# A change to a kernel

A Trainium2 kernel in raw Bass. Each change is traced through the code before it is run; then its result is given, and at the end why.

## The inputs

From the reference program:

~~~python
D_MODEL = 1024
BATCH = 1
SEQ = 256
DEPTH = 1
HEAD_DIM = 128
DSA_HEADS = 4
MOBA_HEADS = 4
IDX_HEADS = 8
IDX_DIM = 64
DSA_TOPK_MAX = 256
MOBA_BLOCK = 256
MOBA_TOPK = 3
D_FF = -(-8 * D_MODEL // 768) * 256
ROPE_THETA = 10000.0
EPS = 1e-6
NEG = -1e30
DSA_Q_BLOCK = 128
MOBA_Q_BLOCK = 32
DSA_W = DSA_HEADS * HEAD_DIM
MOBA_W = MOBA_HEADS * HEAD_DIM
IN_SIZES = (DSA_W, DSA_W, DSA_W, IDX_HEADS * IDX_DIM, IDX_DIM, IDX_HEADS,
            MOBA_W, MOBA_W, MOBA_W, D_MODEL, D_MODEL)
IN_W = sum(IN_SIZES)
N_MOD = 6
DEPTH_2 = 2
N_A_LAYERS = DEPTH_2 // 2
N_B_LAYERS = DEPTH_2 - N_A_LAYERS
D_FF_2 = 2816
CONV_WIDTH = 3
N_HEADS = 16
HEAD_DIM_2 = D_MODEL // N_HEADS
N_KV_GROUPS = 4
HEADS_PER_GROUP = N_HEADS // N_KV_GROUPS
CMP_BLOCK = 32
CMP_STRIDE = 16
CMP_HIDDEN = 4 * HEAD_DIM_2
SEL_BLOCK = 64
N_SELECT = 16
WINDOW = 512
N_BRANCH = 3
N_KV_SLOTS = 6
QUERY_CHUNK = 32
FORCE_SCORE = 1e9
MASK_SCORE = -1e30
_drawn_inputs = setup_inputs
def setup_inputs(seed=0):
    out = dict(first_inputs(seed))
    for name, value in second_inputs(seed + 1).items():
        if name != "x":
            out[name + "_2"] = value
    return out
def setup_inputs(seed=0):
    import zlib
    import numpy as np
    out = dict(_drawn_inputs(seed))
    spreads = {}
    factors = {'g_mix_norm': 3.996,
     'g_ffn_norm': 2.802,
     'g_q_dsa': 8.0,
     'g_k_dsa': 8.0,
     'g_q_moba': 8.0,
     'g_k_moba': 8.0,
     'ffn_norm_2': 4.331,
     'kv_norm_2': 8.0,
     'cmp_pos_2': 3.219,
     'cmp_b1_2': 61.434,
     'k_norm_2': 8.0,
     'q_norm_2': 8.0}
    for name, (base, spread) in spreads.items():
        noise = np.random.default_rng([zlib.crc32(name.encode()), seed]).standard_normal(out[name].shape)
        drawn = base * np.exp(spread * noise) if base else spread * noise
        out[name] = __import__('jax').numpy.asarray(drawn.astype(out[name].dtype))
    for name, factor in factors.items():
        out[name] = (out[name] * factor).astype(out[name].dtype)
    return out
~~~

## The kernel

This version passes the check below. Parts that the changes do not touch are left out, as marked.

~~~python
from contextlib import ExitStack
import numpy as np
import concourse.bass as bass
from concourse import mybir
ALU = mybir.AluOpType
ACT = mybir.ActivationFunctionType
F32 = mybir.dt.float32
F32R = mybir.dt.float32r
BF16 = mybir.dt.bfloat16
AX = mybir.AxisListType
P = 128
T = 256
TT = T // P
D = 1024
KT = D // P
FF = 2816
GC = 256
NJ = FF // GC
# ... lines 19 to 24 stand in the diff
TOPK = 64
NQ, DH, NG = 16, 64, 4
CB, CS = 32, 16
NC = (T - CB) // CS + 1
# ... lines 29 to 42 left out
        for tt in range(TT):
# ... lines 44 to 49 left out
    for tt in range(TT):
# ... lines 51 to 57 left out
def make_plan():
    plan, units = [], []
    def add(kind, **a):
        item = dict(a, kind=kind)
        plan.append(item)
        return item
    def lin(stage, chunk, parts, before_evac=()):
        for part in range(parts):
            add("lin", stage=stage, chunk=chunk, part=part, parts=parts, unit=len(units))
            units.append((stage, chunk, part))
        plan.extend(before_evac)
        add("evac", stage=stage, chunk=chunk)
    def tgroup(stage, n, **a):
        return [dict(a, kind="tp", stage=stage, g=g) for g in range(n)]
    def ffn(f, stage, norm, then=None, begun=False):
        body = add("ffn", f=f, stage=stage, norm=norm, unit=len(units) - (2 if begun else 0), begun=begun)
        for j in range(NJ + 1):
            if j < NJ and not (begun and j == 0):
                units.extend([(stage, j, 0), (stage, j, 1)])
            if j > 0:
                units.append((stage + "_d", j - 1, 0))
        for q in range(4):
            if q == 3 and then:
                plan.extend(tgroup("norm", 2, norm=then))
            add("dn", of=body, q=q)
# ... lines 83 to 90 left out
        add("gu", unit=u, sub=1)
    def lin_out(stage, then):
# ... lines 93 to 106 stand in the diff
        add("nq", pair=0)
# ... lines 108 to 130 left out
    def norm(n, plain):
        if plain:
            plan.extend(tgroup("norm", 4, norm=n))
            add("square")
        else:
            add("square")
            add("scale_x", norm=n)
            plan.extend(tgroup("normf", 4, norm=n))
    def attention(items):
        steps = []
        for i in range(len(items) + 2):
# ... lines 142 to 146 left out
            if i >= 2:
# ... lines 148 to 153 stand in the diff
            add("lin", stage=stage, chunk=chunk, part=number, parts=parts, unit=len(units), sub=q, subs=subs)
            if inside:
                plan.extend(inside[q])
        units.append((stage, chunk, number))
        for a in after:
            plan.extend(a)
        add("then split", unit=len(units) - 1)
    def evac(stage, chunk=0):
        return [dict(kind="evac", stage=stage, chunk=chunk)]
    def mod(m, half):
# ... lines 164 to 171 stand in the diff
        return [dict(kind="topk", tt=tt, piece=piece)]
    def spread(steps, parts):
# ... lines 174 to 232 stand in the diff
    for j in range(4):
# ... lines 234 to 252 left out
    plan.extend([dict(kind="tp", stage="kvt", g=g, c=2) for g in range(2)])
# ... lines 254 to 262 left out
    plan.append(dict(kind="tp", stage="hc", g=0, c=1))
    add("cmp", s=1)
    plan.append(dict(kind="tp", stage="kc", g=0))
# ... lines 266 to 274 left out
    full, s = [], 0
    def split(upto):
        nonlocal s
        while s <= upto and s < len(units):
# ... lines 279 to 286 stand in the diff
        full.append(item)
# ... lines 288 to 295 left out
    count = {}
# ... lines 297 to 314 stand in the diff
        elif k in ("lin", "evac"):
# ... lines 316 to 318 left out
        if k == "evac":
# ... lines 320 to 326 stand in the diff
            if st in ("qb", "kb", "qa", "ka", "qg") or (st == "kv" and item["chunk"]):
                item["nq"] = number("nq")
        if k == "cmp" and item["s"] == 0:
            item["nq"] = number("nq")
# ... lines 331 to 337 stand in the diff
                item["outputs"] = last_p[1] + 1
            if item["stage"] == "p":
                last_p = item["tg"], count.get("it tp", 0)
# ... lines 341 to 348 stand in the diff
            item["pairs_before"] = [count.get(f"pair{q}", 0) for q in range(2)]
        if k in ("qk", "sm", "pv") or (k == "tp" and item["stage"] == "p"):
            item["it"] = number("it " + k)
    find, made = {}, {}
    for item in full:
        k, st = item["kind"], item.get("stage")
# ... lines 355 to 370 left out
        if k == "mod":
# ... lines 372 to 385 stand in the diff
    gate_up = [rows(A["w_gate_up"][0])] + [rows(A["ffn_w_gate_up_2"][l, i]) for l in range(2) for i in range(2)]
# ... lines 387 to 390 left out
    def unit_source(u):
        stage, c, part = units[u]
        ks = slice(4 * part, 4 * part + 4)
        if stage in in_at:
            if stage == "ki":
                return w_in[:, :, in_at["ki"]:in_at["ki"] + ID + IH], KT * (ID + IH)
            at = in_at[stage] + 512 * c
            return w_in[:, ks, at:at + 512], UNIT
        if stage in plain:
# ... lines 400 to 415 left out
    with ExitStack() as ctx:
        def sb(name, shape, dt=F32):
            return ctx.enter_context(nc.sbuf_tensor(name, [P, *shape], dt))
        sems = {}
        def sem(name):
            if name not in sems:
                sems[name] = ctx.enter_context(nc.semaphore(name))
            return sems[name]
        raw = sb("raw_ring", [RING, UNIT])
# ... lines 425 to 437 left out
        cols1 = sb("cols1", [P])
        cols2 = sb("cols2", [56])
        c_act = sb("c_act", [KT, 32])
        modc = sb("modc", [2, 16])
        mod_s = sb("mod_s", [2, KT])
# ... lines 443 to 446 left out
        half = sb("half", [16])
# ... lines 448 to 482 left out
        sig = carve(TT, 2, D)
# ... lines 484 to 486 left out
        acc = carve(2, 512)
# ... lines 488 to 496 left out
        early = [v.rearrange("p (k n) -> p k n", k=4) for v in
                 (arena[:, at:at + UNIT] for at in early_at)]
        hf = pq
        rows1, rows2 = glu_s[:, 0, 0:P], glu_s[:, 0, P:2 * P]
# ... lines 501 to 516 left out
        hc = carve(256)
# ... lines 518 to 526 left out
        kc = carve(2, DH)
# ... lines 528 to 533 left out
        pc = carve(NQ, 32)
# ... lines 535 to 540 left out
        bank = [ctx.enter_context(nc.psum_tensor(f"bank{b}", [P, 512], F32)) for b in range(8)]
# ... lines 542 to 545 left out
        def wait_group(eng, tg):
            eng.wait_ge(sem(f"t_free{tg % 2}"), tg // 2 + 1)
# ... lines 548 to 550 left out
        def wait_pair(eng, pi):
            eng.wait_ge(sem(f"pair_free{pi % 2}"), pair_after[pi])
        def wait_product(eng, stage, chunk):
            eng.wait_ge(sem("unit_used"), find["unit", stage, chunk] + 1)
# ... lines 555 to 573 left out
            def step(self, ins):
                self(ins)
                self.wait()
# ... lines 577 to 580 left out
        def _(sp):
            def fill(slot, words, src):
                v, full = raw[:, slot, 0:words], sem(f"raw_full{slot}")
# ... lines 584 to 587 left out
                for half_ in range(2):
                    sp.dma_start(v[:, :, half_, :], src[:, :, half_, :]).then_inc(full, 16)
            sp.dma_start(const[:, 0:C_COSH], A["const"][:, 0:C_COSH]).then_inc(sem("const_full"), 16)
            sp.dma_start(rows2[0:8, :], A["c"].rearrange("a (r q) -> (a r) q", q=P)).then_inc(sem("c_full"), 16)
            sp.dma_start(rows2[8:56, :], A["b_mod"].rearrange("a (r q) -> (a r) q", q=P)).then_inc(sem("c_full"), 16)
            loops = {}
            for item in plan:
                if item["kind"] == "ffn":
# ... lines 596 to 603 stand in the diff
                    gu = gate_up[f].rearrange("p k (s n) -> p k s n", s=2)
                    with sp.Fori(0, turns) as i:
                        for h in range(2):
                            for q in range(3):
                                rr = r + 3 * h + q
# ... lines 609 to 634 stand in the diff
                    sp.wait_ge(sem(name), value)
                if raws[r][0] == "mod":
                    _, m, hf_ = raws[r]
                    src, words = w_mod[:, 4 * hf_:4 * hf_ + 4, 512 * m:512 * m + 512], UNIT
# ... lines 639 to 645 stand in the diff
            sp.wait_ge(sem("stored"), 16 * TT)
        @block.gpsimd
        def _(pool):
# ... lines 649 to 661 left out
            for item in plan:
# ... lines 663 to 683 left out
                if k == "lin" and item["stage"] == "kv" and item["chunk"] == 0 and item["part"] == 0 and item["sub"] == 0:
                    pool.wait_ge(sem("x_ready"), 4 * xu[5])
                    pool.dma_start(kgb[:, 0:3, :], A["k_norm_2"].rearrange("(o a) b -> o a b", o=1).to_broadcast([P, 3, DH])).then_inc(sem("small_full"), 16)
                    pool.dma_start(kgb[:, 3, :], A["q_norm_2"].to_broadcast([P, DH])).then_inc(sem("small_full"), 16)
                    pool.dma_start(w2, A["cmp_w2_2"].rearrange("s (k p) d -> p s k d", p=P)).then_inc(sem("small_full"), 16)
                    pool.dma_start(b1r[0:1], A["cmp_b1_2"].rearrange("(o s) n -> o s n", o=1)).then_inc(sem("small_full"), 16)
# ... lines 690 to 693 left out
        def _(act):
# ... lines 695 to 700 stand in the diff
                    act.wait_ge(sem("unit_used"), gate)
                words = unit_size(u)
                act.activation(w_hi[:, u % RING, 0:words], raw[:, r % RING, 0:words], ACT.Copy)\
                   .then_inc(sem("hi_ready"), 1)
            for item in plan:
# ... lines 706 to 727 left out
                if k in ("square", "xp") and after_norm:
                    u = after_norm.pop()
                    split(u, unit_raw[u], u - RING + 1)
# ... lines 731 to 737 stand in the diff
                    if st == "norm":
                        col = {2: 16, 3: 48, 4: 24, 5: 64, 6: 32, 7: 56, 8: 40}[item["norm"]]
                        for kk in range(2):
                            ins = act.activation(h_hi[:, 2 * g + kk, :], b[:, kk * T:(kk + 1) * T], ACT.Copy,
                                                 scale=cols1[:, col + 2 * g + kk:col + 2 * g + kk + 1])
# ... lines 743 to 750 stand in the diff
                                                 scale=mod_s[:, n, c:c + 1], bias=modc[:, n, c:c + 1])
# ... lines 752 to 755 left out
                           .then_inc(sem("hi_t"), 1)
# ... lines 757 to 763 stand in the diff
                    elif st == "qi":
                        act.activation(qi_t[:, 2 * g:2 * g + 2, :].rearrange("p a b -> p (a b)"), b[:, :], ACT.Copy)\
                           .then_inc(free, 1)
                    elif st == "ki":
                        act.activation(ki_t, b[:, 0:T], ACT.Copy).then_inc(free, 1)
# ... lines 769 to 864 left out
                            act.wait_ge(sem("t_done"), find["tg", "qn", (0, 1)] + 1)
# ... lines 866 to 881 left out
                        act.wait_ge(sem("t_done"), find["tg", "p", it - 2] + 1)
# ... lines 883 to 885 left out
                    act.wait_ge(sem("o_ready"), 2 * NH * TT)
# ... lines 887 to 902 left out
                        act.wait_ge(sem("t_done"), find["tg", "step", step - 2] + 1)
# ... lines 904 to 926 left out
                    act.wait_ge(sem("t_done"), item["tg"] + 1)
                    act.activation(v_t[:, 2 * item["j"]:2 * item["j"] + 2, 2:2 + T],
                                   bank[6 + item["tg"] % 2][:, :].rearrange("p (a t) -> p a t", a=2), ACT.Copy)\
                       .then_inc(sem(f"t_free{item['tg'] % 2}"), 1)
# ... lines 931 to 955 left out
                        act.wait_ge(sem("t_done"), tg + 1 + two(1))
# ... lines 957 to 972 left out
        def _(dve):
# ... lines 974 to 979 left out
                                  w_hi[:, u % RING, 0:words].bitcast(F32), ALU.subtract).then_inc(sem("raw_done"), 1)
# ... lines 981 to 992 left out
            def update(tt, nb, src, how):
# ... lines 994 to 998 left out
                else:
# ... lines 1000 to 1003 left out
                    tick.step(dve.tensor_tensor(tmp, src, g, ALU.mult))
# ... lines 1005 to 1010 stand in the diff
                    u = after_norm.pop()
# ... lines 1012 to 1017 left out
                    dve.tensor_copy(cols2[:, :], bank[4][:, P:P + 56]).then_inc(sem("cols_ready"), 1)
                    dve.wait_ge(sem("cols_ready"), 1)
# ... lines 1020 to 1027 stand in the diff
                    for tt in range(TT):
                        ins = dve.tensor_scalar(o1[:, tt, :], x[:, tt, :], rstd[:, tt:tt + 1], None, ALU.mult)
                        ins.then_inc(sem("xn_ready"), 1)
                if k == "tp":
# ... lines 1032 to 1037 stand in the diff
                        if which in (2, 5):
                            dve.tensor_copy(gt[:, which // 3, 512 * (g % 2):512 * (g % 2) + 512], b[:, :]).then_inc(free, 1)
                        else:
                            n, at = (0, which) if which < 2 else (1, which - 3)
                            at = 8 * at + 4 * (g % 2)
                            bc = 8 + 4 * g
                            dve.tensor_tensor(modc[:, n, at:at + 4], b[:, 0:4], cols2[:, bc:bc + 4], ALU.add).then_inc(free, 1)
# ... lines 1045 to 1064 left out
                        dve.wait_ge(sem("t_done"), tg + 1)
# ... lines 1066 to 1073 left out
                        dve.wait_ge(sem("t_done"), tg + 1)
                        dve.tensor_copy(pt_s[:, item["it"] % 2, 0:n], b[:, 0:n]).then_inc(free, 1)
                    if st == "pn" and item["c"] % 2:
                        dve.wait_ge(sem("t_done"), tg + 1)
# ... lines 1078 to 1090 left out
                if k == "evac":
                    st, c, pi = item["stage"], item["chunk"], item["pi"]
# ... lines 1093 to 1119 stand in the diff
                        if item["nq"] == 0:
                            dve.wait_ge(sem("gains_full"), 16 * 4)
                            dve.wait_ge(sem("tables_full"), 16)
# ... lines 1123 to 1136 left out
                        dve.wait_ge(sem("t_done"), find["tg", before, 1] + 1)
# ... lines 1138 to 1141 left out
                        if st[0] == "k":
                            for tt in range(TT):
                                rv = ro[:, tt, :].rearrange("p (h w) -> p h w", h=NH)
                                ins = dve.tensor_tensor(rv, rv, qr[:, tt, 0:NH].unsqueeze(2).to_broadcast([P, NH, HD]), ALU.mult)
# ... lines 1146 to 1151 stand in the diff
                    elif st == "ki":
                        wait_pair(dve, pi)
                        dve.wait_ge(sem("tables_full"), 16)
# ... lines 1155 to 1171 left out
                            dve.wait_ge(sem("t_done"), find["tg", "kvt", (1, 1)] + 1)
# ... lines 1173 to 1194 left out
                        dve.scalar_tensor_tensor(sc, rl[:, hh, 0:n], wi[:, item["tt"], h:h + 1], prev, ALU.mult, ALU.add)\
# ... lines 1196 to 1218 left out
                if k == "pv":
# ... lines 1220 to 1226 stand in the diff
                    tick(dve.tensor_copy(eye_h[:, :], ident))
# ... lines 1228 to 1230 left out
                    dve.tensor_scalar(rqp[:, :, :], rqn[:, :, :], -1.0, None, ALU.mult).then_inc(sem("nsa_ready"), 1)
# ... lines 1232 to 1284 left out
                        dve.wait_ge(sem("t_done"), find["tg", "pc", (0, 0)] + 1)
# ... lines 1286 to 1341 left out
                    def step(jb, i=None):
                        two = lambda a: 0 if i is None else a * 2 * i
                        def next_lo(q):
                            u = item["unit"] + (2 + 3 * (jb - 1) if jb else 0) + q + RING
                            if u >= len(units) or u < item["have"]:
                                return
                            lo_split(u, unit_raw[u], two)
                        next_lo(0)
                        for tt in range(TT):
                            dve.wait_ge(sem("sg_ready"), 2 * (item["gi"] + jb) + tt + 1 + two(2))
                            dve.scalar_tensor_tensor(glu_a[:, tt, :], bank[tt][:, GC:2 * GC], rstd[:, tt:tt + 1] if f else 1.0,
                                                     glu_s[:, tt, :], ALU.mult, ALU.mult).then_inc(sem("act_ready"), 1)
                        for q in [1, 2] if 0 < jb < NJ - 1 else [1]:
                            next_lo(q)
                        tg = item["tg"] + jb
                        dve.wait_ge(sem("hi_t"), item["hl"] + jb + 1 + two(1))
                        dve.tensor_tensor(f_lo[:, jb % 2, :, :].rearrange("p a b -> p (a b)"), bank[6 + tg % 2][:, :],
                                          f_hi[:, jb % 2, :, :].rearrange("p a b -> p (a b)").bitcast(F32), ALU.subtract)\
                           .then_inc(sem(f"t_free{tg % 2}"), 1)
# ... lines 1361 to 1384 left out
        def _(pe):
# ... lines 1386 to 1394 left out
                pe.wait_ge(sem("raw_done"), u + 1 + two(3))
# ... lines 1396 to 1416 left out
                ins.then_inc(sem("t_done"), 1)
            for item in plan:
# ... lines 1419 to 1424 left out
                    pe.wait_ge(sem("rows_full"), 16 * 7)
                    pe.transpose(bank[4][:, 0:P], rows1[:, :], ident).then_inc(sem("init_done"), 1)
                if k == "lin":
                    st, c, part, u, pi = item["stage"], item["chunk"], item["part"], item["unit"], item["pi"]
                    sub, subs = item.get("sub", 0), item.get("subs", 1)
                    pe.wait_ge(sem("raw_done"), u + 1)
# ... lines 1431 to 1436 left out
                    if st == "cm":
# ... lines 1438 to 1441 left out
                        for kk in range(8):
                            kt = 8 * part + kk
                            wv = [r_[:, u % RING, 256 * kk:256 * kk + 256] for r_ in (w_hi, w_lo)]
                            ins = three(b[0][0:60, 0:256], xp_hi[:, kt, :], xp_lo[:, kt, :], wv[0], wv[1], False, kt == 15)
# ... lines 1446 to 1452 stand in the diff
                        if "by_tt" not in item and q * subs // len(kts) != sub:
# ... lines 1454 to 1458 left out
                        wv = [r_[:, u % RING, n * q:n * q + n] for r_ in (w_hi, w_lo)]
# ... lines 1460 to 1466 left out
                    elif "by_tt" in item:
                        ins.then_inc(sem("half_done"), 1)
                if k == "tp":
# ... lines 1470 to 1472 left out
                    if "outputs" in item:
# ... lines 1474 to 1492 stand in the diff
                            pe.wait_ge(sem("b_row_full"), 16 * (i5 + 1))
# ... lines 1494 to 1499 left out
                    elif st in ("norm", "normf", "o", "merged"):
                        if st == "norm":
                            pe.wait_ge(sem("x_ready"), 4 * xu[item["norm"]] - (2 if g < 2 else 0))
                            src = x
                        elif st == "normf":
# ... lines 1505 to 1515 stand in the diff
                                at = (2 * g + kk) * P
                                ins = pe.transpose(b[:, kk * T + tt * P:kk * T + (tt + 1) * P], src[:, tt, at:at + P], ident)
                    elif st in ("qb", "kb", "qa", "ka", "qi"):
                        pe.wait_ge(sem("rope_done"), ("qi", "qb", "kb", "qa", "ka").index(st) + 1)
                        for kk in range(2):
                            for tt in range(TT):
                                at = (2 * g + kk) * P
# ... lines 1523 to 1527 left out
                    elif st == "cb":
                        wait_pair(pe, find["pi", "cb", g // 2])
                        for kk in range(2):
                            for tt in range(TT):
                                at = (2 * g + kk) * P
# ... lines 1533 to 1563 left out
                            pe.wait_ge(sem("o_ready"), item["it"] - 1)
# ... lines 1565 to 1571 left out
                    ins.then_inc(sem("t_done"), 1)
# ... lines 1573 to 1686 left out
                    def step(jb, i=None):
                        two = lambda a: 0 if i is None else a * 2 * i
                        u = item["unit"] + (2 + 3 * (jb - 1) if jb else 0)
                        need = item["need"] if jb == 0 else None
                        if jb or not item["begun"]:
                            glu_unit(u, 0, need, two).then_inc(sem("unit_used"), 1)
                        glu_unit(u + 1, 1, need, two).then_inc(sem("unit_used"), 1)
                        u += 2
                        if jb > 0:
                            tg = item["tg"] + jb - 1
                            pe.wait_ge(sem("raw_done"), u + 1 + two(3))
                            pe.wait_ge(sem(f"t_free{tg % 2}"), tg // 2 + 1 + (0 if i is None else i))
                            fb = (jb - 1) % 2
                            for kk in range(2):
                                for tt in range(TT):
                                    for nb in range(2):
                                        ins = down_product(u, fb, kk, nb, tt, jb == 1 and kk == 0, False)
                            ins.then_inc(sem("unit_used"), 1)
                        glu_transposes(item["tg"] + jb, item["gi"] + jb, two, 0 if i is None else i)
# ... lines 1706 to 1719 left out
                        pe.wait_ge(sem("raw_done"), u + 1)
# ... lines 1721 to 1745 left out
~~~

## The check

Each version is built for the chip and then run in the instruction-level simulator with its race detector on. The run must end, and the outputs must be finite and agree with the reference within bounds. A version can fail by a data race, a semaphore race, a deadlock, NaN or inf, wrong values, a read of memory that it has not written, or a refusal by the build. The simulator fills memory that was never written with NaN and refuses most reads of bytes that still belong to an earlier tile.

## Change 1, to the kernel above

~~~diff
--- before.py
+++ after.py
@@ -19,6 +19,7 @@
 UNIT = 2048
 RING = 3
 EARLY = 6
+EARLY_MODS = (2, 0, 3)
 HD = 128
 NH = 4
 IH, ID = 8, 64
@@ -93,14 +94,7 @@
         lin(stage, 0, 2)
         add("lin", stage=stage, chunk=1, part=0, parts=2, unit=len(units))
         units.append((stage, 1, 0))
-        u = len(units)
-        units.append((stage, 1, 1))
-        add("lin", stage=stage, chunk=1, part=1, parts=2, unit=u, sub=0, subs=2, by_tt=True)
-        add("evac", stage=stage, chunk=1, tt=0)
-        plan.extend(tgroup("norm", 2, norm=then))
-        add("lin", stage=stage, chunk=1, part=1, parts=2, unit=u, sub=1, subs=2, by_tt=True)
-        add("evac", stage=stage, chunk=1, tt=1)
-        add("then split", unit=u)
+        by_token_tile(stage, 1, 1, 2, between=tgroup("norm", 2, norm=then))
     def nsa_attention():
         pairs, unit = 2 * len(NSA_STEPS), 0
         add("nsa")
@@ -148,6 +142,15 @@
                 s.append(dict(items[i - 2], kind="pv"))
             steps.append(s)
         return steps
+    def by_token_tile(stage, chunk, number, parts, between=()):
+        u = len(units)
+        units.append((stage, chunk, number))
+        for tt in range(TT):
+            add("lin", stage=stage, chunk=chunk, part=number, parts=parts, unit=u, sub=tt, subs=TT, by_tt=True)
+            add("evac", stage=stage, chunk=chunk, tt=tt)
+            if tt == 0:
+                plan.extend(between)
+        add("then split", unit=u)
     def part(stage, chunk, number, parts, after=(), inside=()):
         subs = len(inside) if inside else 1
         for q in range(subs):
@@ -164,8 +167,10 @@
         return [dict(kind="mod", m=m, half=half)]
     def mod_load(m):
         return mod(m, 0) + mod(m, 1)
-    def mod_row(m):
-        return [dict(kind="tp", stage="mrow", g=m)]
+    def mod_row(m, half):
+        return [dict(kind="tp", stage="mrow", g=m, c=half)]
+    def mod_rows(m):
+        return mod_row(m, 0) + mod_row(m, 1)
     def mod_sum(m):
         return [dict(kind="tp", stage="mod", g=m)]
     def topk(tt, piece):
@@ -174,59 +179,67 @@
         n = 4 * parts
         quarters = [sum(steps[k * len(steps) // n:(k + 1) * len(steps) // n], []) for k in range(n)]
         return [quarters[4 * p_:4 * p_ + 4] for p_ in range(parts)]
-    index = [[[dict(kind="ix", tt=tt, pair=pr)] for pr in range(4)] for tt in range(TT)]
+    index = [[dict(kind="ix", tt=tt, pair=pr)] for tt in range(TT) for pr in range(4)]
     add("init")
-    plan.extend(mod_load(1) + mod_load(0) + mod_row(1) + mod_sum(1))
     add("square")
-    plan.extend(mod_load(2))
+    plan.extend(mod_load(2) + mod_load(0) + mod_rows(2) + mod_sum(2))
     add("scale_x", norm=0)
-    plan.extend(mod_load(3) + mod_row(0) + mod_sum(0) + mod_row(2) + mod_sum(2) + mod_row(3) + mod_sum(3))
-    add("mod_a", norm=0)
+    plan.extend(mod_rows(0) + mod_sum(0))
+    add("mod_a", norm=0, half=0)
+    plan.extend(tgroup("normf", 4, norm=0)[:2])
     add("then split", unit=-RING)
-    plan.extend(tgroup("normf", 2, norm=0))
-    add("then split", unit=1 - RING)
+    plan.extend(mod_load(3) + mod_load(1))
+    add("lin", stage="qi", chunk=0, part=0, parts=2, unit=0, sub=0, subs=1)
+    units.append(("qi", 0, 0))
+    plan.extend(mod_rows(3) + mod_sum(3) + mod_rows(1) + mod_sum(1))
+    add("mod_a", norm=0, half=1)
     plan.extend(tgroup("normf", 4, norm=0)[2:])
-    part("ki", 0, 0, 1)
-    part("qi", 0, 0, 2, [evac("ki"), mod_load(4)])
-    part("qi", 0, 1, 2, [tgroup("ki", 1), mod_row(4)])
-    part("qb", 0, 0, 2, [evac("qi"), mod_sum(4), mod_load(5)])
-    part("qb", 0, 1, 2, [tgroup("qi", 2), mod_row(5)])
-    part("kb", 0, 0, 2, [evac("qb"), mod_sum(5)])
-    part("kb", 0, 1, 2, [tgroup("qb", 2), mod_load(6)], index[0])
-    part("vb", 0, 0, 2, [evac("kb"), mod_row(6)])
-    part("vb", 0, 1, 2, [tgroup("kb", 2), mod_sum(6)], index[1])
+    add("then split", unit=3 - RING)
+    part("qi", 0, 1, 2, [evac("qi"), mod(4, 0)])
+    part("ki", 0, 0, 1, [mod_row(4, 0), evac("ki"), mod(4, 1)])
+    part("qb", 0, 0, 2, [mod_row(4, 1), mod_sum(4), tgroup("ki", 1), mod(5, 0)])
+    part("qb", 0, 1, 2, [tgroup("qi", 2), evac("qb"), mod_row(5, 0), mod(5, 1)])
+    part("kb", 0, 0, 2, [mod_row(5, 1), mod_sum(5), mod(6, 0)])
+    part("kb", 0, 1, 2, [tgroup("qb", 2), evac("kb"), mod_row(6, 0), mod(6, 1)], [index[0], [], index[1], index[2]])
+    part("vb", 0, 0, 2, [mod_row(6, 1), mod_sum(6)], [index[3], [], index[4], index[5]])
+    part("vb", 0, 1, 2, [tgroup("kb", 2), evac("vb")], [index[6], [], index[7], []])
     steps = attention([dict(b="moba", h=h, tt=tt) for h in range(NH) for tt in range(TT)])
     inside = spread(steps, 4)
-    part("ga", 0, 0, 2, [], [evac("vb") + inside[0][0], *inside[0][1:]])
-    part("ga", 0, 1, 2, [topk(0, 0)], inside[1])
-    part("ga", 1, 0, 2, [evac("ga"), topk(0, 1)], inside[2])
-    part("ga", 1, 1, 2, [mod_load(7)], inside[3])
-    part("qa", 0, 0, 2, [evac("ga", 1), mod_row(7), topk(0, 2), topk(0, 3)])
-    part("qa", 0, 1, 2, [mod_sum(7), mod_load(8), topk(1, 0)])
-    part("ka", 0, 0, 2, [evac("qa"), mod_row(8)])
-    part("ka", 0, 1, 2, [tgroup("qa", 2), mod_sum(8), topk(1, 1), mod_load(9)])
-    part("va", 0, 0, 2, [evac("ka"), mod_row(9)])
-    part("va", 0, 1, 2, [tgroup("ka", 2), mod_sum(9), topk(1, 2), topk(1, 3)])
+    part("ga", 0, 0, 2, [topk(0, 0)], inside[0])
+    part("ga", 0, 1, 2, [evac("ga"), topk(0, 1)], inside[1])
+    part("ga", 1, 0, 2, [topk(0, 2)], inside[2])
+    part("ga", 1, 1, 2, [evac("ga", 1), topk(0, 3), mod(7, 0)], inside[3])
+    part("qa", 0, 0, 2, [mod_row(7, 0), mod(7, 1), topk(1, 0)])
+    part("qa", 0, 1, 2, [mod_row(7, 1), mod_sum(7), evac("qa"), mod(8, 0)])
+    part("ka", 0, 0, 2, [mod_row(8, 0), mod(8, 1), topk(1, 1)])
+    part("ka", 0, 1, 2, [tgroup("qa", 2), mod_row(8, 1), mod_sum(8), evac("ka"), mod(9, 0)])
+    part("va", 0, 0, 2, [mod_row(9, 0), mod(9, 1), topk(1, 2)])
+    part("va", 0, 1, 2, [tgroup("ka", 2), mod_row(9, 1), mod_sum(9), evac("va"), topk(1, 3)])
     steps = attention([dict(b="dsa", h=h, tt=tt) for h in range(NH) for tt in range(TT)])
-    inside = spread(steps, 4)
-    part("gb", 0, 0, 2, [], [evac("va") + inside[0][0], *inside[0][1:]])
-    part("gb", 0, 1, 2, [], inside[1])
-    part("gb", 1, 0, 2, [evac("gb")], inside[2])
-    part("gb", 1, 1, 2, [mod_load(10)], inside[3])
-    plan.extend(evac("gb", 1))
+    inside = spread(steps, 3)
+    part("gb", 0, 0, 2, [], inside[0])
+    part("gb", 0, 1, 2, [evac("gb")], inside[1])
+    part("gb", 1, 0, 2, [tgroup("o", 4)[:2]], inside[2])
+    part("gb", 1, 1, 2, [evac("gb", 1), tgroup("o", 4)[2:]])
     add("sigmoid")
-    plan.extend(tgroup("o", 4))
-    part("ba", 0, 0, 1, [mod_row(10)])
-    part("ba", 1, 0, 1, [evac("ba", 0), mod_load(11), mod_sum(10)])
-    part("bb", 0, 0, 1, [evac("ba", 1), mod_row(11)])
-    part("bb", 1, 0, 1, [evac("bb", 0), mod_sum(11)])
-    plan.extend(evac("bb", 1))
-    add("mod_a", norm=1)
-    plan.extend(tgroup("merged", 4))
-    for c in range(2):
-        lin("out1", c, 2)
-    norm(1, False)
-    ffn(0, "f0", 1, then=2)
+    part("bb", 0, 0, 1, [mod(10, 0)])
+    part("ba", 0, 0, 1, [evac("bb", 0), mod_row(10, 0), mod(10, 1)])
+    part("bb", 1, 0, 1, [evac("ba", 0), mod_row(10, 1), mod_sum(10), evac("bb", 1), tgroup("merged", 4)[:2]])
+    add("mod_a", norm=1, half=0)
+    by_token_tile("ba", 1, 0, 1)
+    part("out1", 0, 0, 2, inside=[tgroup("merged", 4)[2:], []])
+    part("out1", 0, 1, 2, [evac("out1", 0), mod(11, 0)])
+    part("out1", 1, 0, 2, [mod(11, 1)])
+    by_token_tile("out1", 1, 1, 2)
+    add("square")
+    plan.extend(mod_rows(11) + mod_sum(11))
+    add("scale_x", norm=1)
+    plan.extend(tgroup("normf", 4, norm=1)[:2])
+    add("gu", unit=len(units), sub=0)
+    plan.extend(tgroup("normf", 4, norm=1)[2:])
+    add("gu", unit=len(units), sub=1)
+    units.extend([("f0", 0, 0), ("f0", 0, 1)])
+    ffn(0, "f0", 1, then=2, begun=True)
     begin_glu("f1", 2)
     ffn(1, "f1", 2, then=3, begun=True)
     begin_glu("cv", 3)
@@ -279,8 +292,6 @@
             full.append(dict(kind="split", unit=s))
             s += 1
     for item in plan:
-        if item["kind"] == "lin" and item["unit"] == 0:
-            split(RING - 1)
         if item["kind"] == "then split":
             split(item["unit"] + RING)
             continue
@@ -297,18 +308,21 @@
     def number(key, n=1):
         count[key] = count.get(key, 0) + n
         return count[key] - n
-    raw = []
+    raw, issue = {}, []
     unit_raw, pair_after, pi_of = {}, {}, {}
+    def transfer(*entry):
+        r = number("early") if entry[0] == "mod" and entry[1] in EARLY_MODS else EARLY + number("ring")
+        raw[r] = entry
+        issue.append(r)
+        return r
     last_p = None
     for item in full:
         k = item["kind"]
         item["n"] = number("kind " + k)
         if k == "split":
-            unit_raw[item["unit"]] = len(raw)
-            raw.append(("unit", item["unit"]))
+            unit_raw[item["unit"]] = transfer("unit", item["unit"])
         if k == "mod":
-            item["raw"] = len(raw)
-            raw.append(("mod", item["m"], item["half"]))
+            item["raw"] = transfer("mod", item["m"], item["half"])
         if k == "lin" and item["part"] == 0 and item.get("sub", 0) == 0:
             pi_of[item["stage"], item["chunk"]] = item["pi"] = number("pi")
             item["pair_before"] = count.get(f"pair{item['pi'] % 2}", 0)
@@ -320,7 +334,7 @@
             st = item["stage"]
             if item.get("tt") == 0:
                 item["half"] = count["half"] - 1
-            if st not in ("out1", "co", "wo"):
+            if st not in ("out1", "co", "wo") and item.get("tt") != 0:
                 pair_after[item["pi"]] = number(f"pair{item['pi'] % 2}") + 1
             if st in ("qi", "qb", "kb", "qa", "ka"):
                 item["rope"] = number("rope")
@@ -331,7 +345,7 @@
         if k == "tp":
             item["tg"] = number("tg")
             if item["stage"] == "mrow":
-                item["of"] = number("mrow")
+                item["of"] = number("mrow") // 2
             if item["stage"] in PAIRED:
                 item["hl"] = number("hl")
             if item["stage"] != "p" and last_p is not None and item["tg"] - last_p[0] <= 2:
@@ -341,8 +355,7 @@
         if k == "ffn":
             item["tg"], item["hl"], item["gi"] = number("tg", NJ), number("hl", NJ), number("gi", NJ)
             for u in range(item["have"], min(item["unit"] + 3 * NJ + RING, len(units))):
-                unit_raw[u] = len(raw)
-                raw.append(("unit", u))
+                unit_raw[u] = transfer("unit", u)
         if k == "glu":
             item["tg"], item["gi"] = number("tg"), number("gi")
         if k in ("gu", "ffn", "glu", "nsa"):
@@ -372,14 +385,13 @@
             find["raw", item["m"], item["half"]] = item["raw"]
         if k in ("lin", "gu", "ffn", "glu"):
             item["need"] = made
-    freed = [("raw_done", r[1] + 1) if r[0] == "unit" else
-             ("mod_used", find["of", r[1]] + 1) if r[2] == 0 else ("t_done", find["tg", "mrow", r[1]] + 1) for r in raw]
-    return full, units, raw, unit_raw, find, pair_after, freed
+    freed = {r: ("raw_done", e[1] + 1) if e[0] == "unit" else ("t_done", find["tg", "mrow", (e[2], e[1])] + 1) for r, e in raw.items()}
+    return full, units, raw, issue, unit_raw, find, pair_after, freed
 def turn(r):
     return (r - EARLY) // RING + 1
 PAIRED = ("norm", "normf", "o", "merged")
 def two_block_program(nc, A, out):
-    plan, units, raws, unit_raw, find, pair_after, freed = make_plan()
+    plan, units, raws, issue, unit_raw, find, pair_after, freed = make_plan()
     def rows(w):
         return w.rearrange("(k p) n -> p k n", p=P)
     w_mod, w_in = rows(A["w_mod"][0]), rows(A["w_in"][0])
@@ -596,8 +608,9 @@
                     first, turns = ffn_loop()
                     u0 = item["unit"] + 2 + 3 * (first - 1) + RING
                     loops[unit_raw[u0]] = (item, first, turns)
-            r = 0
-            while r < len(raws):
+            at = 0
+            while at < len(issue):
+                r = issue[at]
                 if r in loops:
                     item, first, turns = loops[r]
                     f = item["f"]
@@ -609,26 +622,16 @@
                                 sp.wait_ge(sem("raw_done"), raws[rr - RING][1] + 1 + i * 6)
                                 slot = rr % RING
                                 if q < 2:
-                                    at = (i * 2 + (first + 1 + h)) * GC
-                                    src = gu[:, 4 * q:4 * q + 4, :, bass.ds(at, GC)]
+                                    src = gu[:, 4 * q:4 * q + 4, :, bass.ds((i * 2 + (first + 1 + h)) * GC, GC)]
                                 else:
                                     src = down[f][:, bass.ds((i * 2 + (first + h)) * 2, 2), :]
                                 fill(slot, UNIT, src)
-                    r += 6 * turns
+                    at += 6 * turns
                     continue
+                at += 1
                 if r < EARLY:
                     _, m, hf_ = raws[r]
                     sp.dma_start(early[r], w_mod[:, 4 * hf_:4 * hf_ + 4, 512 * m:512 * m + 512]).then_inc(sem(f"early_full{r}"), 16)
-                    r += 1
-                    if r == 2:
-                        r1 = [A["g_mix_norm"], A["g_ffn_norm"], A["ffn_norm_2"], A["mix_norm_2"], A["kv_norm_2"], A["conv_w_2"], A["cmp_pos_2"]]
-                        at = 0
-                        for a in r1:
-                            n = int(np.prod(a.shape)) // P
-                            flat = a if len(a.shape) == 1 else (a.rearrange("a b -> (a b)") if len(a.shape) == 2 else a.rearrange("a b c -> (a b c)"))
-                            sp.dma_start(rows1[at:at + n, :], flat.rearrange("(r q) -> r q", q=P)).then_inc(sem("rows_full"), 16)
-                            at += n
-                        assert at == P
                     continue
                 if r >= RING + EARLY:
                     name, value = freed[r - RING]
@@ -639,7 +642,6 @@
                 else:
                     src, words = unit_source(raws[r][1])
                 fill(r % RING, words, src)
-                r += 1
             for tt in range(TT):
                 sp.wait_ge(sem("x_ready"), 4 * 8)
                 sp.dma_start(out.rearrange("(t p) d -> p t d", p=P)[:, tt, :], x[:, tt, :]).then_inc(sem("stored"), 16)
@@ -695,6 +697,14 @@
             tick = Tick(act, "act_tick")
             after_norm = []
             act.dma_start(x[:, :, :], A["x"][0].rearrange("(t p) d -> p t d", p=P)).then_inc(sem("x_full"), 16)
+            r1 = [A["g_mix_norm"], A["g_ffn_norm"], A["ffn_norm_2"], A["mix_norm_2"], A["kv_norm_2"], A["conv_w_2"], A["cmp_pos_2"]]
+            at = 0
+            for a in r1:
+                n = int(np.prod(a.shape)) // P
+                flat = a if len(a.shape) == 1 else (a.rearrange("a b -> (a b)") if len(a.shape) == 2 else a.rearrange("a b c -> (a b c)"))
+                act.dma_start(rows1[at:at + n, :], flat.rearrange("(r q) -> r q", q=P)).then_inc(sem("rows_full"), 16)
+                at += n
+            assert at == P
             def split(u, r, gate):
                 act.wait_ge(sem(f"raw_full{r % RING}"), 32 * turn(r))
                 if gate is not None:
@@ -731,7 +741,8 @@
                 if k == "tp":
                     st, tg, g = item["stage"], item["tg"], item["g"]
                     b = bank[6 + tg % 2]
-                    if st in PAIRED or st in ("qi", "qb", "kb", "qa", "ka", "ki", "kvt", "qn", "hc", "kc", "pc", "mrow") or \
+                    if st in PAIRED or st in ("qi", "qb", "kb", "qa", "ka", "ki", "kvt", "qn", "hc", "kc", "pc") or \
+                            (st == "mrow" and item["c"] == 0) or \
                             (st == "p" and item["it"] % 2 == 0) or (st == "pn" and item["c"] % 2 == 0):
                         act.wait_ge(sem("t_done"), tg + 1)
                     free = sem(f"t_free{tg % 2}")
@@ -743,8 +754,8 @@
                         ins.then_inc(sem("hi_t"), 1)
                     elif st == "normf":
                         n = item["norm"]
-                        if g == 0:
-                            act.wait_ge(sem("mod_ready"), n + 1)
+                        if g % 2 == 0:
+                            act.wait_ge(sem("mod_ready"), 3 if n else 1 + g // 2)
                         for kk in range(2):
                             c = 2 * g + kk
                             ins = act.activation(hf[:, kk, T * (g % 2):T * (g % 2) + T], b[:, kk * T:(kk + 1) * T], ACT.Identity,
@@ -757,7 +768,7 @@
                     elif st in ("qb", "kb", "qa", "ka"):
                         dst = (q_t if st[0] == "q" else k_t)[:, 2 * g:2 * g + 2, :].rearrange("p a b -> p (a b)")
                         act.activation(dst, b[:, :], ACT.Copy).then_inc(free, 1)
-                    elif st == "mrow":
+                    elif st == "mrow" and item["c"] == 0:
                         if item["of"] >= 2:
                             act.wait_ge(sem("t_done"), find["sum of", item["of"] - 2] + 1)
                         act.activation(acc[:, item["of"] % 2, :], b[:, :], ACT.Copy).then_inc(free, 1)
@@ -1005,6 +1016,11 @@
                     ins = dve.tensor_tensor(xv, tmp, xv, ALU.add)
                 ins.then_inc(sem("x_ready"), 1)
                 updates[0] += 1
+            def wait_rows(item, st, c):
+                if item.get("tt") == 0:
+                    dve.wait_ge(sem("half_done"), item["half"] + 1)
+                else:
+                    wait_product(dve, st, c)
             for item in plan:
                 k = item["kind"]
                 if k in ("square", "xp") and after_norm:
@@ -1020,8 +1036,10 @@
                 if k == "mod_a":
                     n = item["norm"]
                     for g in range(6 * n, 6 * n + 4):
-                        wait_group(dve, find["tg", "mod", g])
-                    dve.scalar_tensor_tensor(mod_s[:, n, :], modc[:, n, 8:16], 1.0, cols1[:, 8 * n:8 * n + 8],
+                        if n or g % 2 == item["half"]:
+                            wait_group(dve, find["tg", "mod", g])
+                    c = slice(0, 8) if n else slice(4 * item["half"], 4 * item["half"] + 4)
+                    dve.scalar_tensor_tensor(mod_s[:, n, c], modc[:, n, 8:16][:, c], 1.0, cols1[:, 8 * n:8 * n + 8][:, c],
                                              ALU.add, ALU.mult).then_inc(sem("mod_ready"), 1)
                 if k == "scale_x":
                     dve.wait_ge(sem("rstd_ready"), item["norm"] + 1)
@@ -1032,6 +1050,11 @@
                     st, tg, g = item["stage"], item["tg"], item["g"]
                     b = bank[6 + tg % 2]
                     free = sem(f"t_free{tg % 2}")
+                    if st == "mrow" and item["c"]:
+                        dve.wait_ge(sem("t_done"), tg + 1)
+                        wait_group(dve, find["tg", "mrow", (0, g)])
+                        a = acc[:, item["of"] % 2, :]
+                        dve.tensor_tensor(a, b[:, :], a, ALU.add).then_inc(free, 1)
                     if st == "mod":
                         dve.wait_ge(sem("t_done"), tg + 1)
                         which = g // 2
@@ -1093,27 +1116,20 @@
                     b = [bank[2 * (pi % 2) + tt] for tt in range(TT)]
                     free = sem(f"pair_free{pi % 2}")
                     if st in ("ba", "bb"):
-                        wait_product(dve, st, c)
                         dve.wait_ge(sem("sig_ready"), 1)
-                        if st == "bb":
-                            wait_pair(dve, find["pi", "ba", c])
-                        for tt in range(TT):
-                            a = 0 if st == "ba" else 1
-                            v = sig[:, tt, a, 512 * c:512 * c + 512]
+                        if st == "ba":
+                            wait_pair(dve, find["pi", "bb", c])
+                        for tt in range(TT) if "tt" not in item else [item["tt"]]:
+                            wait_rows(item, st, c)
+                            v = sig[:, tt, 0 if st == "ba" else 1, 512 * c:512 * c + 512]
+                            ins = dve.tensor_tensor(v, b[tt][:, :], v, ALU.mult)
                             if st == "ba":
-                                ins = dve.tensor_tensor(v, b[tt][:, :], v, ALU.mult)
-                                ins.then_inc(free, 1) if tt else tick(ins)
-                            else:
-                                tick.step(dve.tensor_tensor(v, b[tt][:, :], v, ALU.mult))
-                                ins = dve.tensor_tensor(sig[:, tt, 0, 512 * c:512 * c + 512],
-                                                        sig[:, tt, 0, 512 * c:512 * c + 512], v, ALU.add)
-                                ins.then_inc(free, 1) if tt else tick(ins)
+                                tick.step(ins)
+                                ins = dve.tensor_tensor(v, v, sig[:, tt, 1, 512 * c:512 * c + 512], ALU.add)
+                            ins.then_inc(free, 1) if tt else tick(ins)
                     elif st in ("out1", "co", "wo"):
                         for tt in range(TT) if "tt" not in item else [item["tt"]]:
-                            if item.get("tt") == 0:
-                                dve.wait_ge(sem("half_done"), item["half"] + 1)
-                            else:
-                                wait_product(dve, st, c)
+                            wait_rows(item, st, c)
                             update(tt, c, b[tt][:, :], 0 if st == "out1" else "one")
                     elif st in ("qb", "kb", "qa", "ka"):
                         gi = ("qa", "ka", "qb", "kb").index(st)
@@ -1146,6 +1162,7 @@
                                 ins.then_inc(sem("rope_done"), 1) if tt else tick(ins)
                     elif st == "qi":
                         wait_pair(dve, pi)
+                        dve.wait_ge(sem("tables_full"), 16)
                         for tt in range(TT):
                             rope(ro[:, tt, :], pq[:, tt, :], const[:, C_COSI + tt * ID:C_COSI + (tt + 1) * ID],
                                  const[:, C_SINI + tt * ID:C_SINI + (tt + 1) * ID], IH, ID, "rope_done" if tt else None)
@@ -1220,7 +1237,7 @@
                     it, tt, h = item["it"], item["tt"], item["h"]
                     tick.step(dve.reciprocal(rc[:, it:it + 1], sm[:, it:it + 1]))
                     dve.wait_ge(sem("pv_done"), it + 1)
-                    at = 512 * (item["b"] == "moba") + HD * h
+                    at = 512 * (item["b"] == "dsa") + HD * h
                     dve.tensor_scalar(o1[:, tt, at:at + HD], bank[6 + find["tg", "p", it] % 2][:, T:T + HD], rc[:, it:it + 1], None, ALU.mult)\
                        .then_inc(sem("o_ready"), 1)
                 if k == "nsa":
@@ -1446,7 +1463,7 @@
                         ins.then_inc(sem("unit_used"), 1)
                         continue
                     n = {"ki": 72, "gn": 48}.get(st, 512)
-                    k0 = {"ba": 0, "bb": 4}.get(st, 4 * part)
+                    k0 = {"ba": 4, "bb": 0}.get(st, 4 * part)
                     kts = range(KT) if n < 512 else range(k0, k0 + 4)
                     single = st in ("ki", "gn", "ba", "bb")
                     for q, kt in enumerate(kts):
@@ -1474,19 +1491,17 @@
                         pe.wait_ge(sem("o_ready"), item["outputs"])
                     if st == "mrow":
                         pe.wait_ge(sem("c_ready"), 1)
-                        for hh in range(2):
-                            r = find["raw", g, hh]
-                            if r < EARLY:
-                                pe.wait_ge(sem(f"early_full{r}"), 16)
-                            else:
-                                pe.wait_ge(sem(f"raw_full{r % RING}"), 32 * turn(r))
-                            wv = early[r] if r < EARLY else raw[:, r % RING, :].rearrange("p (k n) -> p k n", k=4)
-                            for kk in range(4):
-                                ins = pe.matmul(b[32 * kk:32 * kk + 32, :], c_act[:, 4 * hh + kk, :], wv[:, kk, :], start=hh == 0, stop=hh == 1)
-                            if hh == 0:
-                                ins.then_inc(sem("mod_used"), 1)
+                        hh = item["c"]
+                        r = find["raw", g, hh]
+                        if r < EARLY:
+                            pe.wait_ge(sem(f"early_full{r}"), 16)
+                        else:
+                            pe.wait_ge(sem(f"raw_full{r % RING}"), 32 * turn(r))
+                        wv = early[r] if r < EARLY else raw[:, r % RING, :].rearrange("p (k n) -> p k n", k=4)
+                        for kk in range(4):
+                            ins = pe.matmul(b[32 * kk:32 * kk + 32, :], c_act[:, 4 * hh + kk, :], wv[:, kk, :], start=True, stop=True)
                     elif st == "mod":
-                        wait_group(pe, find["tg", "mrow", g])
+                        wait_group(pe, find["tg", "mrow", (1, g)])
                         a = acc[:, find["of", g] % 2, :]
                         if g // 2 in (2, 5):
                             i5 = g // 2 // 3
@@ -1505,11 +1520,10 @@
                             pe.wait_ge(sem("xn_ready"), 2 * (item["norm"] + 1))
                             src = o1
                         elif st == "o":
-                            pe.wait_ge(sem("o_ready"), 16)
+                            pe.wait_ge(sem("o_ready"), 8 + 8 * (g // 2))
                             src = o1
                         else:
-                            for c_ in range(2):
-                                wait_pair(pe, find["pi", "bb", c_])
+                            wait_pair(pe, find["pi", "ba", g // 2])
                             src = sig[:, :, 0, :]
                         for kk in range(2):
                             for tt in range(TT):
~~~

### Trace

**Step 1. Hunks in order.**
- `EARLY_MODS = (2, 0, 3)`: which modulation chunks take raw numbers 0..5.
- `by_token_tile` replaces the inline tail of `lin_out`, and also serves `ba` chunk 1 and `out1` chunk 1.
- `mod_row(m, half)`: one transpose group per half.
- The schedule is rewritten: qi before ki, `mod_a` halved, moba outputs first, `bb` before `ba`, gate/up of f0 begun early.
- `raw` becomes a dict and `issue` a list. `freed` uses t_done for both halves.
- `pair_after` skips tt 0. `of` is `number("mrow") // 2`.
- SP walks `issue`. The rows1 loads move to the ACT queue.
- ACT copies mrow half 0 into `acc`, and DVE adds half 1.
- `wait_rows`, the ba/bb evacuation, o1 columns, `k0`, and the o and merged waits change.

**Step 2. Early modulation in two groups.** In order, mrow numbers are 0,1 for m=2, 2,3 for m=0, 4,5 for m=3, 6,7 for m=1, so `of` is 0,1,2,3. Both halves of each m are adjacent among the mrows. Each group writes `b[32*kk:32*kk+32, :]` with `start=True, stop=True`. The four matmuls hit four different quadrants, and the Trainium skill's PSUM page says the bits clear per bank and quadrant, so none disturbs another. Half 0 goes to one bank and half 1 to the other.

Is the sum in `acc` ordered? ACT copies with `then_inc(free, 1)`. DVE does `wait_group(dve, find["tg", "mrow", (0, g)])`, then adds in place and releases its own group. PE does `wait_group(pe, find["tg", "mrow", (1, g)])` before reading `acc`. For `of` 2, ACT first waits on `find["sum of", 0]`, so the overwrite follows the read. All edges are present. The dictionary line is left out, but every user spells the key as (half, m).

**Step 3. `mod_a` halves.** Half 0 waits on groups 0 and 2. Group 0 writes modc 0:4. Group 2 has `which` 1 and writes 8:12. The instruction reads 8:12 and writes mod_s 0:4. ACT for normf g=0,1 uses c 0..3 and waits mod_ready 1. Half 1 waits on groups 1 and 3; ACT at g=2 waits 2 and uses c 4..7. Norm 1 waits on groups 6..9, c is 0:8, and the increment makes 3, which matches `3 if n`. Sums 6..9 all precede it.

**Step 4. Ring, first trips.** Issue order is 0,1,2,3, then unit 0 as r=6, then 4,5 (m=3), then m=1 as r=7,8, then units 1,2,3 as r=9,10,11.
- r=9 waits raw_done 1.
- r=10 waits t_done of mrow (0,1), and r=11 that of (1,1). Both groups stand before those splits in the plan.
- Unit 3's high split waits unit_used 1, given by qi part 0, which is also earlier.
- Next, mod (4,0) is r=12 after raw_done 2, unit 4 is r=13, mod (4,1) is r=14, and unit 5 is r=15 after mrow (4,0). That mrow precedes the split.

Turns for slot 1 are r=7,10,13, giving 1,2,3. They match 32 per fill.

**Step 5. Does the ring lock at mod 11?** Let out1 (0,1) be unit a. After it come mod (11,0) as R, unit a+3 as R+1, mod (11,1) as R+2 and unit a+4 as R+3. R+3 waits for mrow (11,0), which stands after the out1 (1,1) products. ACT and DVE may stop at the split of a+4 until then. PE needs unit a+2, transferred before R and already split, and the pair freed by ba chunk 1. Then mrow (11,0) needs a t bank released by merged copies that precede the blocked split. PE reaches it without the blocked engines, so R+3 is released. The cycle does not close.

**Step 6. The SP loop.** `transfer` gives consecutive ring numbers inside an ffn, so `at += 6 * turns` skips exactly the looped entries. Inlining `ds` removes the clash with `at`.

**Step 7. qi before ki.** rope_done numbers need qi, qb, kb, qa, ka; evacuations keep that order. `evac("qb")` follows `tgroup("qi", 2)`, `evac("kb")` follows qb's, `evac("qa")` follows kb's, and `evac("ka")` follows qa's. The first table reader is now qi, and `dve.wait_ge(sem("tables_full"), 16)` is added for it. `hf = pq`: can qi's product copy overwrite hf while norm groups 2,3 read it? The product part 1 needs their h first, so the copy comes later. Whether ki's rope shares a buffer with qi's `ro` or `pq` stands in left-out lines.

All eight ix items appear once: 0,1,2 in kb, 3,4,5 then 6,7 in vb. qi and ki transposes precede them. topk pieces follow.

**Step 8. Branch order.** pv now writes `512 * (item["b"] == "dsa")`, so moba is in columns 0:512, transposed by groups 0,1 after o_ready 8. bb has `k0` 0 and ba has 4, which agrees. o groups 0,1 overwrite h k-tiles 0..3 after gb (1,0), the last reader of those; gb (1,1) uses 4..7. Groups 2,3 come after it. The Trainium skill's tensor page says matmuls complete in program order, so the transposes' t_done covers the reads.

**Step 9. ba and bb evacuation.** bb writes sig plane 1. ba multiplies into plane 0, `tick.step` waits for all ticks, then adds plane 1. `wait_pair` on bb covers tt 1, and the tick covers tt 0. For ba chunk 1, tt 0 waits half_done and tt 1 waits the product; the pair count rises once, at tt 1. While DVE reads bank tt 0, PE writes the bank of tt 1, a different one. Merged group g waits ba chunk g//2. Groups 0,1 overwrite k-tiles 0..3 after bb (1,0) read them; groups 2,3 follow ba chunk 1 and the out1 sub that reads tiles 0,1.

**Step 10. f0 begun.** `gu` sub 0 and 1 handle unit u, then `units.extend` adds both units, and `ffn(..., begun=True)` points at len-2. `step(0)` skips the first product and runs u+1. The normf groups before it depend on xn_ready, hence on all out1 updates, so banks 0 and 1 are drained.

**Step 11. Unseen places.** `early_at` is left out: mod 3's early buffers are now read after normf 0,1 write `hf`. The rule that fills `after_norm` is left out too; were it to catch ba's trailing split, PE would wait on it before the square.

**Step 12. Forecast.** No printed line leads to a failure. The riskiest new access is DVE's in-place add into `acc`, closed by `wait_group(dve, find["tg", "mrow", (0, g)])`. Remaining doubt is the overlay of the early buffers and the deferred split. The version is expected to pass.

Verdict before the run: it passes the check (chance of passing: 72 in 100).

### Result

The version passed the check. It also gave the right result on a Trainium2 chip.

## Why change 1 passed

A near version deadlocked:

~~~text
DeadlockException: Deadlock detected!
simulate(): machine quiescent with 32 timeline(s) still parked — deadlock:
  core 0 I-1346: parked on SemWait { wait: SyncWait { sync_type: semaphore, id: 112, ant_name: Some("t_done"), wait_mode: sem_ge_imm, wait_value: Some(71), wait_reg: None }, receive_overhead_ns: 8 }
  core 0 I-158: parked on SemWait { wait: SyncWait { sync_type: semaphore, id: 111, ant_name: Some("raw_done"), wait_mode: sem_ge_imm, wait_value: Some(31), wait_reg: None }, receive_overhead_ns: 0 }
[cut]
~~~

From that version to this one:

~~~diff
--- before.py
+++ after.py
@@ -335,5 +335,5 @@
             if item.get("tt") == 0:
                 item["half"] = count["half"] - 1
-            if st not in ("out1", "co", "wo"):
+            if st not in ("out1", "co", "wo") and item.get("tt") != 0:
                 pair_after[item["pi"]] = number(f"pair{item['pi'] % 2}") + 1
             if st in ("qi", "qb", "kb", "qa", "ka"):
~~~

The change splits the `ba` chunk 1 evacuation into two `evac` items with one `pi`. The place most easily broken is the planner's count of pair releases. The runtime releases once: `ins.then_inc(free, 1) if tt else tick(ins)` raises `pair_free` only for tt 1. The planner must therefore count once, and `item.get("tt") != 0` does that.

The near version lacks the condition. Only `out1`, `co` and `wo` were exempt there, so both `ba` items ran `number(...) + 1`. With c earlier releases on that parity, `pair_after` became c+2 while the hardware count reached c+1. The first wait to meet this is likely `wait_pair(pe, find["pi", "ba", g // 2])` at merged group 2, placed inside `out1` chunk 0. PE would stop there, and the other engines behind it.

The message shows the parked waits, `t_done` 71 and `raw_done` 31. It prints no `pair_free` wait in the uncut part, so the link to merged group 2 is likely, not named. The one differing line ties the deadlock to the count. The deciding rule comes from the code: a planned wait value must not exceed the increments that can be made before the waiting engine goes on.

In the kernel before the change the only per-tile evacuations in the printed plan came from `lin_out`, whose calls are left out; `out1` and `ba` were both evacuated whole.

The trace in hindsight. The forecast was right. Step 9 decided the case: "the pair count rises once, at tt 1", after step 1 had noted that `pair_after` skips tt 0. It did not draw out that a second count would leave merged group 2 waiting, and step 12 named the add into `acc` as the riskiest access instead. Recounted: raw 10 and 11 wait on mrow (0,1) and (1,1), slot 1 turns are 1, 2, 3, and ix items split 3, 3, 2. Steps 2, 7, 9 and 11 rested partly on left-out lines: the `find` keys, ki's buffers, how `tick.step` waits, `early_at` and `after_norm`. The pass in the simulator and the right result on the chip settle those doubts for this version.

To carry over. When one evacuation is split into per-tile items, count the planner's increments for the pair against the runtime's `then_inc` for each item, and check every later wait on that parity.
